# A change to a kernel

A Trainium2 kernel in raw Bass. Each change is traced through the code before it is run; then its result is given, and at the end why.

## The inputs

From the reference program:

~~~python
D_MODEL = 1024
BATCH = 1
SEQ = 512
DEPTH = 2
N_A_LAYERS = DEPTH // 2
N_B_LAYERS = DEPTH - N_A_LAYERS
CONV_WIDTH = 2 * D_MODEL
CONV_KERNEL = 31
N_HEADS = 16
QK_NOPE_DIM = 128
QK_ROPE_DIM = 64
V_HEAD_DIM = 128
KV_LORA_RANK = D_MODEL // 4
Q_LORA_RANK = D_MODEL // 2
ROPE_THETA = 10000.0
Q_BLOCK = 128
LN_EPS = 1e-5
RMS_EPS = 1e-6
MASK_VALUE = -1e30
kernel_name = "yoco_conformer_conv_mla_deepnorm"
_drawn_inputs = setup_inputs
def setup_inputs(seed: int = 0) -> dict:
    key = jax.random.key(seed)
    ks = jax.random.split(key, 20)
    f32 = jnp.float32
    beta = (8.0 * DEPTH) ** -0.25
    E = CONV_WIDTH
    HV = N_HEADS * V_HEAD_DIM
    def dense(k, shape, fan_in, scale=1.0):
        return jax.random.normal(k, shape, f32) * (scale * fan_in ** -0.5)
    def gain(k, shape):
        return 1.0 + 0.02 * jax.random.normal(k, shape, f32)
    def small(k, shape):
        return 0.02 * jax.random.normal(k, shape, f32)
    return {
        "x": jax.random.normal(ks[0], (BATCH, SEQ, D_MODEL), f32),
        "positions": jnp.broadcast_to(jnp.arange(SEQ, dtype=jnp.int32), (BATCH, SEQ)),
        "ln_g": gain(ks[1], (DEPTH, D_MODEL)),
        "ln_b": small(ks[2], (DEPTH, D_MODEL)),
        "a_w_in": dense(ks[3], (N_A_LAYERS, D_MODEL, 3 * E), D_MODEL),
        "a_b_in": small(ks[4], (N_A_LAYERS, 3 * E)),
        "a_conv_w": dense(ks[5], (N_A_LAYERS, CONV_KERNEL, E), CONV_KERNEL),
        "a_conv_b": small(ks[6], (N_A_LAYERS, E)),
        "a_norm_g": gain(ks[7], (N_A_LAYERS, E)),
        "a_norm_b": small(ks[8], (N_A_LAYERS, E)),
        "a_w_out": dense(ks[9], (N_A_LAYERS, E, D_MODEL), E, beta),
        "a_b_out": small(ks[10], (N_A_LAYERS, D_MODEL)),
        "kv_w_down": dense(ks[11], (D_MODEL, KV_LORA_RANK + QK_ROPE_DIM), D_MODEL),
        "kv_norm_g": gain(ks[12], (KV_LORA_RANK,)),
        "kv_w_uk": dense(ks[13], (KV_LORA_RANK, N_HEADS, QK_NOPE_DIM), KV_LORA_RANK),
        "kv_w_uv": dense(ks[14], (KV_LORA_RANK, N_HEADS, V_HEAD_DIM), KV_LORA_RANK),
        "b_w_in": dense(ks[15], (N_B_LAYERS, D_MODEL, Q_LORA_RANK + HV), D_MODEL),
        "b_q_norm_g": gain(ks[16], (N_B_LAYERS, Q_LORA_RANK)),
        "b_w_uq": dense(ks[17], (N_B_LAYERS, Q_LORA_RANK, N_HEADS, QK_NOPE_DIM + QK_ROPE_DIM), Q_LORA_RANK),
        "b_w_out": dense(ks[18], (N_B_LAYERS, HV, D_MODEL), HV, beta),
    }
def setup_inputs(seed=0):
    import zlib
    import numpy as np
    out = dict(_drawn_inputs(seed))
    spreads = {}
    factors = {'a_b_in': 8.0,
     'a_conv_b': 8.0,
     'a_norm_g': 8.0,
     'a_norm_b': 8.0,
     'a_b_out': 4.085,
     'kv_norm_g': 8.0,
     'b_q_norm_g': 8.0}
    for name, (base, spread) in spreads.items():
        noise = np.random.default_rng([zlib.crc32(name.encode()), seed]).standard_normal(out[name].shape)
        drawn = base * np.exp(spread * noise) if base else spread * noise
        out[name] = __import__('jax').numpy.asarray(drawn.astype(out[name].dtype))
    for name, factor in factors.items():
        out[name] = (out[name] * factor).astype(out[name].dtype)
    return out
~~~

## The kernel

This version passes the check below. Parts that the changes do not touch are left out, as marked.

~~~python
from contextlib import ExitStack
import numpy as np
import concourse.bass as bass
from concourse import mybir
F32 = mybir.dt.float32
F32R = mybir.dt.float32r
I32 = mybir.dt.int32
ALU = mybir.AluOpType
ACT = mybir.ActivationFunctionType
P = 128
BANK = 512
DEPTH = 2
D_MODEL = 1024
SEQ = 512
CONV_WIDTH = 2 * D_MODEL
TAPS = 31
PAD = TAPS - 1
N_HEADS = 16
NOPE = 128
ROPE = 64
V_DIM = 128
KV_RANK = D_MODEL // 4
Q_RANK = D_MODEL // 2
ALPHA = (2.0 * DEPTH) ** 0.25
LN_EPS = 1e-5
RMS_EPS = 1e-6
MASK_VALUE = -1e30
MAX_START = -3e38
SM_SCALE = float((NOPE + ROPE) ** -0.5)
ROPE_THETA = 10000.0
KD = D_MODEL // P
CT = CONV_WIDTH // P
RT = SEQ // P
KQ = Q_RANK // P
KV = KV_RANK // P
PAIRS = N_HEADS // 2
HALVES = D_MODEL // BANK
ROUND = 4
ROUNDS = CT // ROUND
CHUNK = KD * P
# ... lines 41 to 43 left out
LATENTS = KV + 1 + KQ
ROPE_CHUNK = LAT0 + KV
BZ0 = LAT0 + LATENTS
FIN0 = BZ0 + N_HEADS
RAW_SLOTS = 2
SLOTS = 4
RESIDENT = SLOTS
UV = 0
QR = UV + KV * 2 * V_DIM
UK = QR + KQ * 2 * ROPE
QN = UK + KV * 2 * NOPE
BUNDLE = QN + KQ * 2 * NOPE
BUNDLE_PARTS = ((UV, UK), (UK, BUNDLE))
V_BIN = 0
V_CONVB = V_BIN + 3 * CT
V_NG = V_CONVB + CT
V_NB = V_NG + CT
V_KVG = V_NB + CT
V_QG = V_KVG + KV
V_ALL = V_QG + KQ
TWO_PI = 2.0 * np.pi
PI_A = 6.28125
PI_B = float(np.float32(np.floor((TWO_PI - PI_A) * 2.0 ** 20) / 2.0 ** 20))
PI_C = float(np.float32(TWO_PI - PI_A - PI_B))
ROUNDER = 1.5 * 2.0 ** 23
PI_SAFE = 3.1415925
def wait(eng, semaphore, value):
    if not isinstance(value, int) or value > 0:
        eng.wait_ge(semaphore, value)
def trunk_kernel(nc, x, positions, ln_g, ln_b, a_w_in, a_b_in, a_conv_w, a_conv_b, a_norm_g,
# ... lines 74 to 85 left out
    with ExitStack() as ctx:
        def sem(name):
            return ctx.enter_context(nc.semaphore(name))
        place = [-(-nc.sbuf_base // 32) * 32]
        def region(words):
            at = place[0]
            place[0] = at + -(-words * 4 // 32) * 32
            assert place[0] <= nc.sbuf_usable_end
            return at
        def at(name, base, offset_words, shape, dtype=F32):
            return nc.alloc_sbuf_tensor_at(name, shape, dtype, offset=base + 4 * offset_words)
        def own(name, shape, dtype=F32):
            words = 1
            for n in shape[1:]:
                words *= n
            return at(name, region(words), 0, shape, dtype)
        TILE = SEQ
# ... lines 103 to 109 left out
        ident = own("ident", [P, P])
# ... lines 111 to 123 left out
        top = own("top", [P, RT])
        neg_top = own("neg_top", [P, RT])
        denom = own("denom", [P, RT])
        waited = own("waited", [P, RT])
        inv_denom = own("inv_denom", [P, RT])
# ... lines 129 to 182 left out
        k_hi = [at(f"k_hi{i}", reg_acc, (0 + i) * TILE, [P, SEQ], F32R) for i in range(2)]
        k_lo = [at(f"k_lo{i}", reg_acc, (2 + i) * TILE, [P, SEQ], F32R) for i in range(2)]
        q_hi = [at(f"q_hi{i}", reg_acc, (4 + i) * TILE, [P, SEQ], F32R) for i in range(2)]
        q_lo = [at(f"q_lo{i}", reg_acc, (6 + i) * TILE, [P, SEQ], F32R) for i in range(2)]
        v_hi = [at(f"v_hi{i}", reg_acc, (8 + 2 * i) * TILE, [P, RT, 2 * V_DIM], F32R) for i in range(2)]
        v_lo = [at(f"v_lo{i}", reg_acc, (12 + 2 * i) * TILE, [P, RT, 2 * V_DIM], F32R) for i in range(2)]
        qr_hi = [at(f"qr_hi{i}", reg_e, i * TILE, [P, SEQ], F32R) for i in range(2)]
        qr_lo = [at(f"qr_lo{i}", reg_e, (2 + i) * TILE, [P, SEQ], F32R) for i in range(2)]
        bundle_raw = at("bundle_raw", reg_xt, 8 * TILE, [P, BUNDLE])
        bundle_hi = [at(f"bundle_hi{i}", reg_w, i * BUNDLE, [P, BUNDLE], F32R) for i in range(2)]
        bundle_lo = [at(f"bundle_lo{i}", reg_w, (2 + i) * BUNDLE, [P, BUNDLE], F32R) for i in range(2)]
        prob_at = [0, 1, 3, 6]
        prob = at("prob", reg_xt, 8 * TILE + BUNDLE, [P, 10 * P])
        pt_hi = at("pt_hi", reg_x, 0, [P, RT, SEQ], F32R)
        pt_lo = at("pt_lo", reg_x, 4 * TILE, [P, RT, SEQ], F32R)
        fg_hi = [at(f"fg_hi{i}", reg_u, i * TILE, [P, SEQ], F32R) for i in range(4)]
        fg_lo = [at(f"fg_lo{i}", reg_u, (4 + i) * TILE, [P, SEQ], F32R) for i in range(4)]
        bank = [ctx.enter_context(nc.psum_tensor(f"bank{i}", [P, BANK], F32)) for i in range(8)]
        x_landed = [sem(f"x_landed{r}") for r in range(RT)]
        small_landed = sem("small_landed")
        w_landed = [sem(f"w_landed{i}") for i in range(RAW_SLOTS)]
        w_hi_ready, w_lo_ready, w_used = sem("w_hi_ready"), sem("w_lo_ready"), sem("w_used")
        consts_ready = sem("consts_ready")
        vec_turned, taps_turned, vec_ready = sem("vec_turned"), sem("taps_turned"), sem("vec_ready")
        taps_hi_ready, taps_lo_ready, taps_ready = sem("taps_hi_ready"), sem("taps_lo_ready"), sem("taps_ready")
# ... lines 208 to 236 left out
        scores_done, masked, neg_top_ready, exp_done, inv_ready, prob_ready = (
            sem("scores_done"), sem("masked"), sem("neg_top_ready"), sem("exp_done"),
            sem("inv_ready"), sem("prob_ready"))
        prob_turned, pt_hi_ready, pt_lo_ready, pv_done, gate_ready = (
            sem("prob_turned"), sem("pt_hi_ready"), sem("pt_lo_ready"), sem("pv_done"), sem("gate_ready"))
        ln_rows_landed = sem("ln_rows_landed")
        stored = sem("stored")
        SMALL_DMAS = 9
        MEAN_AT, VAR_AT = 4, 9
        PROJ_BANK = (7, 5, 6, 7, 5, 5, 6)
        SQUARE_STEPS = (2 * KV - 1, 2 * KV - 1 + 2 * KQ - 1)
        def landed_value(c):
            extra = 16 if isinstance(c, int) and c >= ROPE_CHUNK and (c - ROPE_CHUNK) % RAW_SLOTS == 0 else 0
            return 16 * (c // RAW_SLOTS + 1) + extra
        def heads_loop(eng, step):
            with eng.Fori(0, ROUNDS - 1) as g:
                for s in range(1, ROUND + 1):
                    step(g, s)
            for s in range(1, ROUND):
                step(ROUNDS - 1, s)
        block = ctx.enter_context(nc.Block())
        @block.sync
        def _(sp):
# ... lines 260 to 272 left out
            def raw_free(c):
                wait(sp, w_hi_ready, c - RAW_SLOTS + 1)
                wait(sp, w_lo_ready, c - RAW_SLOTS + 1)
            def load_columns(c, slot, source, column, n=P):
                sp.dma_start(w_raw[slot][:].rearrange("p (k m) -> p k m", m=P),
                             source[:, :, bass.ds(column, P)]).then_inc(w_landed[slot], 16)
            def load_value_gate(j):
                for s in range(ROUND):
                    for w in range(2):
                        raw_free(2 * ROUND * j + 2 * s + w)
                        load_columns(None, w, w_in_a, w * CONV_WIDTH + (ROUND * j + s) * P)
# ... lines 284 to 290 left out
            def load_output_a(k):
                raw_free(OUT0 + k)
                sp.dma_start(w_raw[k % 2][:], w_out_a[k]).then_inc(w_landed[k % 2], 16)
# ... lines 294 to 331 left out
            def load_bundle(p):
                wait(sp, bundle_hi_ready, 2 * p)
                wait(sp, bundle_lo_ready, 2 * p)
                for off, source in ((UK, w_uk), (UV, w_uv)):
                    sp.dma_start(bundle_raw[:, off:off + KV * 2 * NOPE].rearrange("p (k m) -> p k m", k=KV),
# ... lines 337 to 344 left out
            def swap_rotary(p):
                sp.wait_ge(proj_hi_ready, 7 * p + 3)
                for b in range(4):
                    sp.dma_start(qr_swap[32 * b:32 * b + 32, :], qr_raw[32 * (b ^ 1):32 * (b ^ 1) + 32, :]
                                 ).then_inc(q_swapped, 16)
# ... lines 350 to 385 left out
            def split_lo(c, raw, slot):
                pool.wait_ge(w_hi_ready, c + 1)
                wait(pool, w_used, c - SLOTS + 1)
                nc.gpsimd.tensor_tensor(w_lo[slot][:], w_raw[raw][:], w_hi[slot][:].bitcast(F32),
                                        ALU.subtract).then_inc(w_lo_ready, 1)
            def glu(t, slot):
                pool.wait_ge(evacuated, 2 * t + 2)
                nc.gpsimd.tensor_tensor(u[:, bass.ds(t, 1), PAD:].rearrange("p o n -> p (o n)"), val[slot][:], sig[slot][:],
                                        ALU.mult).then_inc(u_ready, 1)
            def value_gate(j):
                for s in range(ROUND):
                    t = ROUND * j + s
                    for w in range(2):
                        split_lo(2 * t + w, w, (2 * s + w) % SLOTS)
                    if not isinstance(t, int) or t > 0:
                        glu(t - 1, (s - 1) % 2)
                    if not isinstance(j, int) or j > 0:
                        if s < 2:
                            conv_matrices(j, s)
                        if s == 2:
                            conv_input_lo(j)
            def conv_matrices(j, part):
                pool.wait_ge(w_used, 2 * ROUND * j - 1)
                lo, hi = (0, TAPS // 2) if part == 0 else (TAPS // 2, TAPS)
                n = hi - lo
                taps = conv_w_hi[:, bass.ds(j * (ROUND * TAPS) - TAPS + lo, n)].bitcast(F32)
                nc.gpsimd.tensor_tensor(diag_hi[:, lo:hi, :],
                                        ident[:].unsqueeze(1).broadcast_to([P, n, P]),
                                        taps.unsqueeze(2).broadcast_to([P, n, P]),
                                        ALU.mult).then_inc(diag_hi_ready, 1)
            def conv_input_lo(j):
                pool.wait_ge(cu_hi_ready, j)
                nc.gpsimd.tensor_tensor(cu_lo[:], u[:, bass.ds(ROUND * j - 1, 1), :].rearrange("p o n -> p (o n)"),
                                        cu_hi[:].bitcast(F32), ALU.subtract).then_inc(cu_lo_ready, 1)
# ... lines 420 to 432 left out
            def rstd_of_row(n):
                pool.wait_ge(var_row_ready, n + 1)
                nc.gpsimd.tensor_scalar(rstd_row[:, 0:1], mean_var[:, 1:2], LN_EPS, None, ALU.add
                                        ).then_inc(rstd_step, 1)
                pool.wait_ge(rstd_step, n + 1)
                nc.gpsimd.tensor_tensor(rstd_row[:, 1:2], rstd_row[:, 0:1], minus_half[:], ALU.pow
                                        ).then_inc(rstd_row_ready, 1)
            def add_ln_bias(n, r, rows):
                pool.wait_ge(row_scaled, n + 1)
                nc.gpsimd.tensor_tensor(res[:, r, :], res[:, r, :], rows[:, 1, :], ALU.add
                                        ).then_inc(row_ready, 1)
# ... lines 444 to 463 left out
            def split_bundle_lo(p, slot):
                for part, (lo, hi) in enumerate(BUNDLE_PARTS):
                    pool.wait_ge(bundle_hi_ready, 2 * p + part + 1)
                    nc.gpsimd.tensor_tensor(bundle_lo[slot][:, lo:hi], bundle_raw[:, lo:hi],
                                            bundle_hi[slot][:, lo:hi].bitcast(F32), ALU.subtract
                                            ).then_inc(bundle_lo_ready, 1)
            def rotate(p, slot):
                pool.wait_ge(q_swapped, 64 * (p + 1))
                nc.gpsimd.tensor_tensor(qr_raw[:], qr_raw[:], cos[:], ALU.mult).then_inc(rope_step, 1)
                nc.gpsimd.tensor_tensor(qr_swap[:], qr_swap[:], sin[:], ALU.mult).then_inc(rope_step, 1)
                pool.wait_ge(rope_step, 2 * p + 2)
                nc.gpsimd.tensor_tensor(qr_raw[:], qr_raw[:], qr_swap[:], ALU.add).then_inc(qr_rotated, 1)
                pool.wait_ge(qr_hi_ready, p + 1)
                nc.gpsimd.tensor_tensor(qr_lo[slot][:], qr_raw[:], qr_hi[slot][:].bitcast(F32), ALU.subtract
                                        ).then_inc(qr_lo_ready, 1)
# ... lines 479 to 496 left out
        def _(act):
# ... lines 498 to 509 left out
            def split_hi(c, raw, slot, landed):
                act.wait_ge(w_landed[raw], landed)
                wait(act, w_used, c - SLOTS + 1)
                nc.scalar.activation(w_hi[slot][:], w_raw[raw][:], ACT.Copy).then_inc(w_hi_ready, 1)
            def keep_value_gate(t, s):
                wait(act, u_ready, t - 1)
                act.wait_ge(w_used, 2 * t + 1)
                nc.scalar.activation(val[s % 2][:], bank[2 * s % 4][:], ACT.Identity,
                                     bias=vec[:, bass.ds(V_BIN + t, 1)]).then_inc(evacuated, 1)
                act.wait_ge(w_used, 2 * t + 2)
                nc.scalar.activation(sig[s % 2][:], bank[(2 * s + 1) % 4][:], ACT.Sigmoid,
                                     bias=vec[:, bass.ds(V_BIN + CT + t, 1)]).then_inc(evacuated, 1)
# ... lines 522 to 535 left out
            def conv_matrices(j, part):
                if part == 0:
                    act.wait_ge(w_used, 2 * ROUND * j - 1)
                for k in range(*((0, TAPS // 2) if part == 0 else (TAPS // 2, TAPS))):
                    nc.scalar.activation(
                        diag_lo[:, k, :], ident[:], ACT.Copy,
                        scale=conv_w_lo[:, bass.ds(j * (ROUND * TAPS) - TAPS + k, 1)].bitcast(F32)
                    ).then_inc(diag_lo_ready, 1)
            def conv_input_hi(j):
                act.wait_ge(u_ready, ROUND * j)
                nc.scalar.activation(cu_hi[:], u[:, bass.ds(ROUND * j - 1, 1), :].rearrange("p o n -> p (o n)"),
                                     ACT.Copy).then_inc(cu_hi_ready, 1)
            def keep_conv(j):
                act.wait_ge(pe_conv_done, j)
                nc.scalar.activation(acc[:, bass.ds(ROUND * j - 1, 1), :].rearrange("p o n -> p (o n)"), bank[6][:],
                                     ACT.Identity, bias=vec[:, bass.ds(V_CONVB + ROUND * j - 1, 1)]
                                     ).then_inc(pe_conv_kept, 1)
# ... lines 553 to 562 left out
            def keep_z(i):
                act.wait_ge(w_used, Z0 + i + 1)
                nc.scalar.activation(z_a[:, i, :], bank[i % 4][:], ACT.Silu,
                                     bias=vec[:, V_BIN + 2 * CT + i:V_BIN + 2 * CT + i + 1]
                                     ).then_inc(evacuated, 1)
            def z_split(i):
                c = Z0 + i
                split_hi(c, c % 2, c % SLOTS, landed_value(c))
            def square(t):
                act.wait_ge(centered, t + 1)
                wait(act, vsum_done, t - 1)
                nc.scalar.activation(sq[t % 2][:], acc[:, t, :], ACT.Square).then_inc(squared, 1)
            def branch_silu(t):
                act.wait_ge(scaled, t + 1)
                nc.scalar.activation(acc[:, t, :], acc[:, t, :], ACT.Silu,
                                     bias=vec[:, V_NB + t:V_NB + t + 1], scale=vec[:, V_NG + t:V_NG + t + 1]
                                     ).then_inc(silu_done, 1)
            def branch_hi(k):
                act.wait_ge(gated, k + 1)
                nc.scalar.activation(g_hi[:, k, :], acc[:, k, :], ACT.Copy).then_inc(g_hi_ready, 1)
            SILU_AT = VAR_AT + 2
            for i in range(CT):
# ... lines 585 to 631 left out
            def keep_latent(n):
                act.wait_ge(w_used, LAT0 + n + 1)
                nc.scalar.activation(lat[:, n, :], bank[n % 4][:], ACT.Copy).then_inc(evacuated, 1)
            def keep_gate(i):
                act.wait_ge(w_used, BZ0 + i + 1)
                nc.scalar.activation(gate[:, i, :], bank[(LATENTS + i) % 4][:], ACT.Silu).then_inc(evacuated, 1)
            def latent_hi(m, out_ap, in_ap):
                act.wait_ge(lat_scaled, m + 1)
                nc.scalar.activation(out_ap, in_ap, ACT.Copy).then_inc(lat_hi_ready, 1)
            for n in range(2, LATENTS + N_HEADS):
                c = LAT0 + n
# ... lines 643 to 661 left out
            def split_bundle_hi(p, slot):
                act.wait_ge(bundle_landed, 96 * (p + 1))
                wait(act, proj_done, 7 * (p - 1))
                for lo, hi in BUNDLE_PARTS:
                    nc.scalar.activation(bundle_hi[slot][:, lo:hi], bundle_raw[:, lo:hi], ACT.Copy
                                         ).then_inc(bundle_hi_ready, 1)
            def keep_pair(p, slot):
                for half in range(2):
                    act.wait_ge(proj_done, 7 * p + half + 1)
                    nc.scalar.activation(v_hi[slot][:, 2 * half:2 * half + 2, :],
                                         bank[PROJ_BANK[half]][:].rearrange("p (t n) -> p t n", t=2), ACT.Copy
                                         ).then_inc(proj_hi_ready, 1)
                act.wait_ge(proj_done, 7 * p + 3)
                wait(act, qr_lo_ready, p)
                nc.scalar.activation(qr_raw[:], bank[PROJ_BANK[2]][:], ACT.Copy).then_inc(proj_hi_ready, 1)
            def keep_head(p, e):
                for n, tile in ((0, k_hi), (1, q_hi)):
                    act.wait_ge(proj_done, 7 * p + 3 + 2 * e + n + 1)
                    nc.scalar.activation(tile[e][:], bank[PROJ_BANK[3 + 2 * e + n]][:], ACT.Copy
                                         ).then_inc(proj_hi_ready, 1)
            def rotary_hi(p, slot):
                act.wait_ge(qr_rotated, p + 1)
                nc.scalar.activation(qr_hi[slot][:], qr_raw[:], ACT.Copy).then_inc(qr_hi_ready, 1)
            def exps(h):
                act.wait_ge(neg_top_ready, h + 1)
                for b in range(RT):
                    n = (b + 1) * P
                    block_ = prob[:, prob_at[b] * P:prob_at[b] * P + n]
                    nc.scalar.activation(block_, block_, ACT.Exp, bias=neg_top[:, b:b + 1], scale=SM_SCALE,
                                         accum_out=denom[:, b:b + 1]).then_inc(exp_done, 1)
            def transposed_hi(h):
                for b in range(RT):
                    act.wait_ge(prob_turned, RT * h + b + 1)
                    nc.scalar.activation(pt_hi[:, 0:b + 1, b * P:(b + 1) * P],
                                         bank[2 + b % 2][:, 0:(b + 1) * P].rearrange("p (k n) -> p k n", k=b + 1),
                                         ACT.Copy).then_inc(pt_hi_ready, 1)
            act.wait_ge(w_used, FIN0)
            split_bundle_hi(0, 0)
            split_bundle_hi(1, 1)
            keep_pair(0, 0)
            keep_head(0, 0)
            rotary_hi(0, 0)
            keep_head(0, 1)
            exps(0)
            keep_pair(1, 1)
            transposed_hi(0)
            def head(g, s):
                h = ROUND * g + s
# ... lines 710 to 726 left out
            for k in range(CT):
                c = FIN0 + k
                split_hi(c, c % 2, c % SLOTS, landed_value(c))
                act.wait_ge(gate_ready, k + 1)
                wait(act, w_used, c - SLOTS + 1)
                nc.scalar.activation(fg_hi[k % 4][:], gate[:, k, :], ACT.Copy).then_inc(g_hi_ready, 1)
        @block.vector
        def _(dve):
# ... lines 735 to 737 left out
            def chained(instruction):
                instruction.then_inc(table_step, 1)
                steps[0] += 1
                dve.wait_ge(table_step, steps[0])
# ... lines 742 to 753 left out
            chained(nc.vector.tensor_scalar(angle[:], angle[:], PI_SAFE, -PI_SAFE, ALU.min, ALU.max))
            nc.vector.tensor_scalar(angle[:], angle[:], freq[:, 1:2], None, ALU.mult).then_inc(angles_ready, 1)
            for q in range(2 * RT):
                r, half = q // 2, q % 2
                dve.wait_ge(xt_hi_ready, q + 1)
                cut = (slice(None), slice(4 * half, 4 * half + 4), slice(r * P, (r + 1) * P))
                nc.vector.tensor_tensor(xt_lo[cut], bank[q % 4][:].rearrange("p (k n) -> p k n", k=4),
                                        xt_hi[cut].bitcast(F32), ALU.subtract).then_inc(xt_lo_ready, 1)
                if q == 1:
                    dve.wait_ge(taps_hi_ready, 1)
                    nc.vector.tensor_copy(conv_w[:], bank[4][:, 0:CT * TAPS]).then_inc(taps_ready, 1)
                    nc.vector.tensor_tensor(conv_w_lo[:], bank[4][:, 0:CT * TAPS], conv_w_hi[:].bitcast(F32),
                                            ALU.subtract).then_inc(taps_lo_ready, 1)
            DVE_TILES = ROUND - 1
            def convolve(first, count, done):
                dve.wait_ge(u_ready, first + count)
                for k in range(TAPS):
                    for i in range(count):
# ... lines 772 to 782 left out
            def add_to_csum(t, n):
                wait(dve, csum_done, n)
                nc.vector.tensor_tensor(csum[:], csum[:], acc[:, bass.ds(t, 1), :].rearrange("p o n -> p (o n)"),
                                        ALU.add).then_inc(csum_done, 1)
            def convolve_round(j):
                convolve(ROUND * j, DVE_TILES, DVE_TILES * TAPS * j)
                for i in range(DVE_TILES):
                    dve.wait_ge(tap_done, DVE_TILES * TAPS * (j + 1) - DVE_TILES + i + 1)
                    add_to_csum(ROUND * j + i, ROUND * j - 1 + i)
                dve.wait_ge(pe_conv_kept, j)
                add_to_csum(ROUND * j - 1, ROUND * j - 1 + DVE_TILES)
# ... lines 794 to 808 left out
            for t in range(CT + 2):
# ... lines 810 to 813 left out
                if t >= 2:
                    dve.wait_ge(squared, t - 1)
                    wait(dve, vsum_done, t - 2)
                    nc.vector.tensor_tensor(vsum[:], vsum[:], sq[t % 2][:], ALU.add).then_inc(vsum_done, 1)
            stat_count = [0]
            def stat(instruction):
                instruction.then_inc(stat_step, 1)
                stat_count[0] += 1
                dve.wait_ge(stat_step, stat_count[0])
            def refined_rstd(var, std, t, rstd, ready):
                stat(nc.vector.reciprocal(rstd, std))
                stat(nc.vector.tensor_tensor(t, rstd, rstd, ALU.mult))
                stat(nc.vector.tensor_tensor(t, t, var, ALU.mult))
                stat(nc.vector.tensor_scalar(t, t, -0.5, 1.5, ALU.mult, ALU.add))
                nc.vector.tensor_tensor(rstd, rstd, t, ALU.mult).then_inc(ready, 1)
# ... lines 829 to 835 left out
            def gate_branch(t):
                dve.wait_ge(silu_done, t + 1)
                dve.wait_ge(evacuated, Z0 + t + 1)
                nc.vector.tensor_tensor(acc[:, t, :], acc[:, t, :], z_a[:, t, :], ALU.mult).then_inc(gated, 1)
            def branch_lo(t):
                dve.wait_ge(g_hi_ready, t + 1)
                nc.vector.tensor_tensor(g_lo[:, t, :], acc[:, t, :], g_hi[:, t, :].bitcast(F32), ALU.subtract
                                        ).then_inc(g_lo_ready, 1)
# ... lines 844 to 850 left out
            def row_norm(n, r, rows, scale):
                dve.wait_ge(y_done, n + 1)
                for half in range(HALVES):
                    cut = res[:, r, half * BANK:(half + 1) * BANK]
                    nc.vector.scalar_tensor_tensor(out=cut, in0=cut, scalar=scale, in1=bank[2 * r + half][:],
                                                   op0=ALU.mult, op1=ALU.add).then_inc(y_step, 1)
                wait(dve, row_scaled, n)
                for half in range(HALVES):
                    dve.wait_ge(y_step, 5 * n + half + 1)
# ... lines 860 to 864 left out
                nc.vector.tensor_scalar(res[:, r, :], res[:, r, :], mean_var[:, 0:1], rstd_row[:, 1:2],
                                        ALU.subtract, ALU.mult).then_inc(y_step, 1)
                dve.wait_ge(y_step, 5 * n + 5)
                nc.vector.tensor_tensor(res[:, r, :], res[:, r, :], rows[:, 0, :], ALU.mult
                                        ).then_inc(row_scaled, 1)
            def turned_lo(q):
                r, half = q // 2, q % 2
                cut = (slice(None), slice(4 * half, 4 * half + 4), slice(r * P, (r + 1) * P))
                dve.wait_ge(ht_hi_ready, q + 1)
                nc.vector.tensor_tensor(ht_lo[cut], bank[q][:].rearrange("p (k n) -> p k n", k=4),
                                        ht_hi[cut].bitcast(F32), ALU.subtract).then_inc(ht_lo_ready, 1)
            dve.wait_ge(res_ready, RT)
            for r in range(RT):
# ... lines 878 to 886 left out
            def b_next(instruction):
                instruction.then_inc(b_step, 1)
                bcount[0] += 1
                dve.wait_ge(b_step, bcount[0])
# ... lines 891 to 914 left out
                    nc.vector.tensor_tensor(lat[:, KV, :], lat[:, KV, :], k_swap[:], ALU.add).then_inc(lat_scaled, 1)
                    continue
                gain = V_KVG + m if m < KV else V_QG + m - KV - 1
                nc.vector.scalar_tensor_tensor(out=lat[:, m, :], in0=lat[:, m, :], scalar=vec[:, gain:gain + 1],
                                               in1=b_rstd[:, 0 if m < KV else 1, :], op0=ALU.mult, op1=ALU.mult
                                               ).then_inc(lat_scaled, 1)
            for m in range(LATENTS):
                dve.wait_ge(lat_hi_ready, m + 1)
                hi, lo = ((ckv_hi[:, m, :], ckv_lo[:, m, :]) if m < KV else (kr_hi[:], kr_lo[:]) if m == KV
                          else (cq_hi[:, m - KV - 1, :], cq_lo[:, m - KV - 1, :]))
                nc.vector.tensor_tensor(lo, lat[:, m, :], hi.bitcast(F32), ALU.subtract).then_inc(lat_lo_ready, 1)
            def mask_scores(h):
                for b in range(RT):
                    n = (b + 1) * P
                    dve.wait_ge(scores_done, RT * h + b + 1)
                    nc.vector.memset(waited[:, b:b + 1], 0.0)
                    nc.vector.tensor_tensor_reduce(prob[:, prob_at[b] * P:prob_at[b] * P + n], bank[b % 2][:, 0:n],
                                                   mask[:, SEQ - n:SEQ], 1.0, MAX_START, ALU.add, ALU.max,
                                                   top[:, b:b + 1]).then_inc(masked, 1)
                dve.wait_ge(masked, RT * h + RT)
                nc.vector.tensor_scalar(neg_top[:], top[:], -SM_SCALE, None, ALU.mult).then_inc(neg_top_ready, 1)
            def normalise(h):
                dve.wait_ge(exp_done, RT * (h + 1))
                nc.vector.reciprocal(inv_denom[:], denom[:]).then_inc(inv_ready, 1)
                dve.wait_ge(inv_ready, h + 1)
                for b in range(RT):
                    block_ = prob[:, prob_at[b] * P:(prob_at[b] + b + 1) * P]
                    nc.vector.tensor_scalar(block_, block_, inv_denom[:, b:b + 1], None, ALU.mult
                                            ).then_inc(prob_ready, 1)
            def pair_lo(p, slot):
                for half in range(2):
                    dve.wait_ge(proj_hi_ready, 7 * p + half + 1)
                    cut = (slice(None), slice(2 * half, 2 * half + 2), slice(None))
                    nc.vector.tensor_tensor(v_lo[slot][cut], bank[PROJ_BANK[half]][:].rearrange("p (t n) -> p t n", t=2),
                                            v_hi[slot][cut].bitcast(F32), ALU.subtract).then_inc(proj_lo_ready, 1)
            def head_lo(p, e):
                for n, (hi, lo) in enumerate(((k_hi, k_lo), (q_hi, q_lo))):
                    dve.wait_ge(proj_hi_ready, 7 * p + 3 + 2 * e + n + 1)
                    nc.vector.tensor_tensor(lo[e][:], bank[PROJ_BANK[3 + 2 * e + n]][:], hi[e][:].bitcast(F32),
                                            ALU.subtract).then_inc(proj_lo_ready, 1)
            def transposed_lo(h):
                for b in range(RT):
                    dve.wait_ge(pt_hi_ready, RT * h + b + 1)
                    cut = (slice(None), slice(0, b + 1), slice(b * P, (b + 1) * P))
                    nc.vector.tensor_tensor(pt_lo[cut], bank[2 + b % 2][:, 0:(b + 1) * P].rearrange(
                        "p (k n) -> p k n", k=b + 1), pt_hi[cut].bitcast(F32), ALU.subtract
                    ).then_inc(pt_lo_ready, 1)
            def gate_head(h):
                dve.wait_ge(pv_done, h + 1)
                tile = gate[:, bass.ds(h, 1), :].rearrange("p o n -> p (o n)")
                nc.vector.tensor_tensor(tile, bank[4][:], tile, ALU.mult).then_inc(gate_ready, 1)
            dve.wait_ge(consts_ready, 6)
            dve.wait_ge(w_used, FIN0)
            pair_lo(0, 0)
            head_lo(0, 0)
            head_lo(0, 1)
            mask_scores(0)
            normalise(0)
            pair_lo(1, 1)
# ... lines 974 to 1000 left out
        def _(pe):
            def product(out_ap, parts, start, stop):
                last = None
                for n, (s_hi, s_lo, m_hi, m_lo) in enumerate(parts):
                    for m, (a, b) in enumerate(((s_lo, m_hi), (s_hi, m_lo), (s_hi, m_hi))):
                        last = nc.tensor.matmul(out_ap, a, b, start=(start and n == 0 and m == 0),
                                                stop=(stop and n == len(parts) - 1 and m == 2))
                return last
            pe.wait_ge(consts_ready, 6)
            for r in range(RT):
                pe.wait_ge(x_landed[r], 16)
                for half in range(2):
                    q = 2 * r + half
                    wait(pe, xt_lo_ready, q - 3)
                    for k in range(4):
                        last = nc.tensor.transpose(bank[q % 4][:, k * P:(k + 1) * P],
                                                   x_in[:, r, (4 * half + k) * P:(4 * half + k + 1) * P], ident[:])
                    last.then_inc(x_turned, 1)
                if r == 0:
                    pe.wait_ge(small_landed, 16 * SMALL_DMAS)
                    for t in range(CT):
                        last = nc.tensor.transpose(bank[4][:, t * TAPS:(t + 1) * TAPS],
                                                   taps_raw[:, t * P:(t + 1) * P], ident[0:TAPS, 0:TAPS])
                    last.then_inc(taps_turned, 1)
                    nc.tensor.transpose(bank[5][:, 0:V_ALL], vec_raw[:], ident[0:V_ALL, 0:V_ALL]
                                        ).then_inc(vec_turned, 1)
            def columns(c, slot, out_bank, bank_free, hi, lo):
                pe.wait_ge(w_hi_ready, c + 1)
                pe.wait_ge(w_lo_ready, c + 1)
                wait(pe, evacuated, bank_free)
                parts = [(w_hi[slot][:, k * P:(k + 1) * P], w_lo[slot][:, k * P:(k + 1) * P],
                          hi[:, k, :], lo[:, k, :]) for k in range(KD)]
                product(bank[out_bank][:], parts, True, True).then_inc(w_used, 1)
            def value_gate(j):
                for s in range(ROUND):
                    for w in range(2):
                        c = 2 * ROUND * j + 2 * s + w
                        columns(c, (2 * s + w) % SLOTS, (2 * s + w) % 4, c - 3, xt_hi, xt_lo)
                    if s == 2 and (not isinstance(j, int) or j > 0):
                        convolve(j)
            def convolve(j):
                pe.wait_ge(diag_hi_ready, 2 * j)
                pe.wait_ge(diag_lo_ready, TAPS * j)
                pe.wait_ge(cu_lo_ready, j)
                pe.wait_ge(evacuated, 2 * ROUND * j)
                parts = [(diag_hi[:, k, :], diag_lo[:, k, :], cu_hi[:, k:k + SEQ], cu_lo[:, k:k + SEQ])
                         for k in range(TAPS)]
                product(bank[6][:], parts, True, True).then_inc(pe_conv_done, 1)
            pe.wait_ge(xt_lo_ready, 2 * RT)
            value_gate(0)
            with pe.Fori(1, ROUNDS) as j:
                value_gate(j)
            for i in range(CT):
                if i == 3:
                    convolve(ROUNDS)
                if i == MEAN_AT:
                    pe.wait_ge(csum_done, CT)
                    nc.tensor.matmul(bank[7][:], ones[:], csum[:], start=True, stop=True).then_inc(mean_done, 1)
                if i == VAR_AT:
                    pe.wait_ge(vsum_done, CT)
                    nc.tensor.matmul(bank[7][:], ones[:], vsum[:], start=True, stop=True).then_inc(var_done, 1)
                columns(Z0 + i, i % SLOTS, i % 4, Z0 + i - 3, xt_hi, xt_lo)
            def output_projection(c0, hi, lo, ring, banks_free):
                def tile(k, r):
                    c = c0 + k
                    cut = slice(r * P, (r + 1) * P)
                    for half in range(HALVES):
                        cols = slice(half * BANK, (half + 1) * BANK)
                        last = product(bank[2 * r + half][:],
                                       [(hi(k)[:, cut], lo(k)[:, cut], w_hi[c % SLOTS][:, cols], w_lo[c % SLOTS][:, cols])],
                                       k == 0, k == CT - 1)
                    return last
                def arrive(k):
                    pe.wait_ge(w_hi_ready, c0 + k + 1)
                    pe.wait_ge(w_lo_ready, c0 + k + 1)
                    pe.wait_ge(g_lo_ready, ring * CT + k + 1)
                for k in range(CT - RESIDENT):
                    arrive(k)
                    for r in range(RT):
                        if k == 0 and r in banks_free:
                            pe.wait_ge(*banks_free[r])
                        last = tile(k, r)
                    last.then_inc(w_used, 1)
                for r in range(RT):
                    for k in range(CT - RESIDENT, CT):
# ... lines 1086 to 1088 left out
                        if r == RT - 1 and k < CT - 1:
                            last.then_inc(w_used, 1)
                    last.then_inc(y_done, 1)
            output_projection(OUT0, lambda k: g_hi[:, k, :], lambda k: g_lo[:, k, :], 0,
                              {0: (evacuated, OUT0 - 2), 1: (evacuated, OUT0), 3: (var_ready, 1)})
            if only_a:
                return
            for q in range(2 * RT):
                r, half = q // 2, q % 2
                pe.wait_ge(row_ready, r + 1)
                for k in range(4):
                    last = nc.tensor.transpose(bank[q][:, k * P:(k + 1) * P],
                                               res[:, r, (4 * half + k) * P:(4 * half + k + 1) * P], ident[:])
                    if q == k == 0:
                        last.then_inc(w_used, 1)
                last.then_inc(h_turned, 1)
            pe.wait_ge(ht_lo_ready, 2 * RT)
            for n in range(LATENTS):
                c = LAT0 + n
                columns(c, c % SLOTS, n % 4, OUT0 + n - 3 if n >= 4 else 0, ht_hi, ht_lo)
            def gate_round(j):
                for s in range(ROUND):
                    c = BZ0 + ROUND * j + s
                    columns(c, (BZ0 + s) % SLOTS, (LATENTS + s) % 4,
                            OUT0 + LATENTS + ROUND * j + s - 3, ht_hi, ht_lo)
# ... lines 1114 to 1120 left out
            def project_pair(p, slot):
# ... lines 1122 to 1124 left out
                for half in range(2):
                    wait(pe, proj_lo_ready, 6 * p - 3 if half == 0 else 6 * p - 1)
                    for t in range(2):
                        cut = slice((2 * half + t) * P, (2 * half + t + 1) * P)
                        last = product(bank[PROJ_BANK[half]][:, t * 2 * V_DIM:(t + 1) * 2 * V_DIM],
                                       [(ckv_hi[:, k, cut], ckv_lo[:, k, cut], bh[:, cols[k]], bl[:, cols[k]])
                                        for k in range(KV)], True, True)
                    last.then_inc(proj_done, 1)
                wait(pe, proj_lo_ready, 6 * p)
                cols = [slice(QR + k * 2 * ROPE, QR + (k + 1) * 2 * ROPE) for k in range(KQ)]
                product(bank[PROJ_BANK[2]][:], [(bh[:, cols[k]], bl[:, cols[k]], cq_hi[:, k, :], cq_lo[:, k, :])
# ... lines 1136 to 1144 left out
                if e == 0:
                    pe.wait_ge(proj_lo_ready, 6 * p + 2)
                else:
                    pe.wait_ge(proj_hi_ready, 7 * p + 3)
                cols = [slice(QN + k * 2 * NOPE + e * NOPE, QN + k * 2 * NOPE + (e + 1) * NOPE) for k in range(KQ)]
                product(bank[PROJ_BANK[4 + 2 * e]][:],
                        [(bh[:, cols[k]], bl[:, cols[k]], cq_hi[:, k, :], cq_lo[:, k, :]) for k in range(KQ)],
                        True, True).then_inc(proj_done, 1)
            def scores(h, p, e, slot):
                pe.wait_ge(proj_lo_ready, 6 * p + 4 + 2 * e)
                pe.wait_ge(qr_lo_ready, p + 1)
                half = slice(e * ROPE, (e + 1) * ROPE)
                for b in range(RT):
                    n = (b + 1) * P
                    cut = slice(b * P, n)
                    wait(pe, masked, RT * h + b - 1)
                    product(bank[b % 2][:, 0:n],
                            [(q_hi[e][:, cut], q_lo[e][:, cut], k_hi[e][:, 0:n], k_lo[e][:, 0:n]),
                             (qr_hi[slot][half, cut], qr_lo[slot][half, cut], kr_hi[half, 0:n], kr_lo[half, 0:n])],
                            True, True).then_inc(scores_done, 1)
            def turn(h):
                for b in range(RT):
                    pe.wait_ge(prob_ready, RT * h + b + 1)
                    wait(pe, pt_lo_ready, RT * h + b - 1)
                    for k in range(b + 1):
                        last = nc.tensor.transpose(bank[2 + b % 2][:, k * P:(k + 1) * P],
                                                   prob[:, (prob_at[b] + k) * P:(prob_at[b] + k + 1) * P], ident[:])
                    last.then_inc(prob_turned, 1)
            def attend(h, e, slot):
                pe.wait_ge(pt_lo_ready, RT * (h + 1))
                wait(pe, gate_ready, h)
                cols = slice(e * V_DIM, (e + 1) * V_DIM)
                for k in range(RT):
                    last = product(bank[4][:, k * P:], [(v_hi[slot][:, k, cols], v_lo[slot][:, k, cols],
                                                        pt_hi[:, k, k * P:], pt_lo[:, k, k * P:])],
                                   k == 0, k == RT - 1)
                last.then_inc(pv_done, 1)
            pe.wait_ge(lat_lo_ready, LATENTS)
            pe.wait_ge(b_var_ready, 2)
# ... lines 1184 to 1208 left out
INPUTS = ["x", "positions", "ln_g", "ln_b", "a_w_in", "a_b_in", "a_conv_w", "a_conv_b", "a_norm_g",
          "a_norm_b", "a_w_out", "a_b_out", "kv_w_down", "kv_norm_g", "kv_w_uk", "kv_w_uv", "b_w_in",
          "b_q_norm_g", "b_w_uq", "b_w_out"]
def kernel(**inputs):
# ... lines 1213 to 1218 left out
    pair = _np.arange(0, ROPE, 2, dtype=_np.float32) / _np.float32(ROPE)
    table = _np.ones((P, 2), _np.float32)
    table[:, 0] = _np.tile(_np.power(_np.float32(ROPE_THETA), -pair), 4)
    table[:, 1] = _np.tile(_np.repeat(_np.array([-1.0, 1.0], _np.float32), ROPE // 2), 2)
    arrays["in_rope_freq_dram"] = table
    args = [nc.dram_tensor(name, a.shape, _mybir.dt.from_np(a.dtype), kind="ExternalInput").ap()
            for name, a in arrays.items()]
    args.append(nc.dram_tensor("out_0_dram", (1, SEQ, D_MODEL), _mybir.dt.float32, kind="ExternalOutput").ap())
# ... lines 1227 to 1229 left out
~~~

## The check

Each version is built for the chip and then run in the instruction-level simulator with its race detector on. The run must end, and the outputs must be finite and agree with the reference within bounds. A version can fail by a data race, a semaphore race, a deadlock, NaN or inf, wrong values, a read of memory that it has not written, or a refusal by the build. The simulator fills memory that was never written with NaN and refuses most reads of bytes that still belong to an earlier tile.

## Change 1, to the kernel above

~~~diff
--- before.py
+++ after.py
@@ -192,6 +192,8 @@
         bundle_hi = [at(f"bundle_hi{i}", reg_w, i * BUNDLE, [P, BUNDLE], F32R) for i in range(2)]
         bundle_lo = [at(f"bundle_lo{i}", reg_w, (2 + i) * BUNDLE, [P, BUNDLE], F32R) for i in range(2)]
         prob_at = [0, 1, 3, 6]
+        score_order = (3, 2, 1, 0)
+        turn_groups = (((3, 0),), ((2, 0), (0, 3 * P)), ((1, 0),))
         prob = at("prob", reg_xt, 8 * TILE + BUNDLE, [P, 10 * P])
         pt_hi = at("pt_hi", reg_x, 0, [P, RT, SEQ], F32R)
         pt_lo = at("pt_lo", reg_x, 4 * TILE, [P, RT, SEQ], F32R)
@@ -683,18 +685,20 @@
                 act.wait_ge(qr_rotated, p + 1)
                 nc.scalar.activation(qr_hi[slot][:], qr_raw[:], ACT.Copy).then_inc(qr_hi_ready, 1)
             def exps(h):
-                act.wait_ge(neg_top_ready, h + 1)
-                for b in range(RT):
+                for i, b in enumerate(score_order):
+                    if i % 2 == 0:
+                        act.wait_ge(neg_top_ready, 2 * h + i // 2 + 1)
                     n = (b + 1) * P
                     block_ = prob[:, prob_at[b] * P:prob_at[b] * P + n]
                     nc.scalar.activation(block_, block_, ACT.Exp, bias=neg_top[:, b:b + 1], scale=SM_SCALE,
                                          accum_out=denom[:, b:b + 1]).then_inc(exp_done, 1)
             def transposed_hi(h):
-                for b in range(RT):
-                    act.wait_ge(prob_turned, RT * h + b + 1)
-                    nc.scalar.activation(pt_hi[:, 0:b + 1, b * P:(b + 1) * P],
-                                         bank[2 + b % 2][:, 0:(b + 1) * P].rearrange("p (k n) -> p k n", k=b + 1),
-                                         ACT.Copy).then_inc(pt_hi_ready, 1)
+                for g, group in enumerate(turn_groups):
+                    act.wait_ge(prob_turned, 3 * h + g + 1)
+                    for b, first in group:
+                        nc.scalar.activation(pt_hi[:, 0:b + 1, b * P:(b + 1) * P],
+                                             bank[3 - g][:, first:first + (b + 1) * P].rearrange(
+                                                 "p (k n) -> p k n", k=b + 1), ACT.Copy).then_inc(pt_hi_ready, 1)
             act.wait_ge(w_used, FIN0)
             split_bundle_hi(0, 0)
             split_bundle_hi(1, 1)
@@ -924,23 +928,27 @@
                           else (cq_hi[:, m - KV - 1, :], cq_lo[:, m - KV - 1, :]))
                 nc.vector.tensor_tensor(lo, lat[:, m, :], hi.bitcast(F32), ALU.subtract).then_inc(lat_lo_ready, 1)
             def mask_scores(h):
-                for b in range(RT):
+                for i, b in enumerate(score_order):
                     n = (b + 1) * P
-                    dve.wait_ge(scores_done, RT * h + b + 1)
+                    dve.wait_ge(scores_done, RT * h + i + 1)
                     nc.vector.memset(waited[:, b:b + 1], 0.0)
-                    nc.vector.tensor_tensor_reduce(prob[:, prob_at[b] * P:prob_at[b] * P + n], bank[b % 2][:, 0:n],
+                    nc.vector.tensor_tensor_reduce(prob[:, prob_at[b] * P:prob_at[b] * P + n], bank[i % 2][:, 0:n],
                                                    mask[:, SEQ - n:SEQ], 1.0, MAX_START, ALU.add, ALU.max,
                                                    top[:, b:b + 1]).then_inc(masked, 1)
-                dve.wait_ge(masked, RT * h + RT)
-                nc.vector.tensor_scalar(neg_top[:], top[:], -SM_SCALE, None, ALU.mult).then_inc(neg_top_ready, 1)
+                    if i % 2 == 1:
+                        dve.wait_ge(masked, RT * h + i + 1)
+                        nc.vector.tensor_scalar(neg_top[:, b:b + 2], top[:, b:b + 2], -SM_SCALE, None, ALU.mult
+                                                ).then_inc(neg_top_ready, 1)
             def normalise(h):
-                dve.wait_ge(exp_done, RT * (h + 1))
-                nc.vector.reciprocal(inv_denom[:], denom[:]).then_inc(inv_ready, 1)
-                dve.wait_ge(inv_ready, h + 1)
-                for b in range(RT):
-                    block_ = prob[:, prob_at[b] * P:(prob_at[b] + b + 1) * P]
-                    nc.vector.tensor_scalar(block_, block_, inv_denom[:, b:b + 1], None, ALU.mult
-                                            ).then_inc(prob_ready, 1)
+                for half, blocks in enumerate(((3, 2), (0, 1))):
+                    dve.wait_ge(exp_done, RT * h + 2 * half + 2)
+                    pair = slice(min(blocks), min(blocks) + 2)
+                    nc.vector.reciprocal(inv_denom[:, pair], denom[:, pair]).then_inc(inv_ready, 1)
+                    dve.wait_ge(inv_ready, 2 * h + half + 1)
+                    for b in blocks:
+                        block_ = prob[:, prob_at[b] * P:(prob_at[b] + b + 1) * P]
+                        nc.vector.tensor_scalar(block_, block_, inv_denom[:, b:b + 1], None, ALU.mult
+                                                ).then_inc(prob_ready, 1)
             def pair_lo(p, slot):
                 for half in range(2):
                     dve.wait_ge(proj_hi_ready, 7 * p + half + 1)
@@ -953,12 +961,15 @@
                     nc.vector.tensor_tensor(lo[e][:], bank[PROJ_BANK[3 + 2 * e + n]][:], hi[e][:].bitcast(F32),
                                             ALU.subtract).then_inc(proj_lo_ready, 1)
             def transposed_lo(h):
-                for b in range(RT):
-                    dve.wait_ge(pt_hi_ready, RT * h + b + 1)
-                    cut = (slice(None), slice(0, b + 1), slice(b * P, (b + 1) * P))
-                    nc.vector.tensor_tensor(pt_lo[cut], bank[2 + b % 2][:, 0:(b + 1) * P].rearrange(
-                        "p (k n) -> p k n", k=b + 1), pt_hi[cut].bitcast(F32), ALU.subtract
-                    ).then_inc(pt_lo_ready, 1)
+                n = 0
+                for g, group in enumerate(turn_groups):
+                    n += len(group)
+                    dve.wait_ge(pt_hi_ready, RT * h + n)
+                    for b, first in group:
+                        cut = (slice(None), slice(0, b + 1), slice(b * P, (b + 1) * P))
+                        nc.vector.tensor_tensor(pt_lo[cut], bank[3 - g][:, first:first + (b + 1) * P].rearrange(
+                            "p (k n) -> p k n", k=b + 1), pt_hi[cut].bitcast(F32), ALU.subtract
+                        ).then_inc(pt_lo_ready, 1)
             def gate_head(h):
                 dve.wait_ge(pv_done, h + 1)
                 tile = gate[:, bass.ds(h, 1), :].rearrange("p o n -> p (o n)")
@@ -1154,21 +1165,26 @@
                 pe.wait_ge(proj_lo_ready, 6 * p + 4 + 2 * e)
                 pe.wait_ge(qr_lo_ready, p + 1)
                 half = slice(e * ROPE, (e + 1) * ROPE)
-                for b in range(RT):
+                for i, b in enumerate(score_order):
                     n = (b + 1) * P
                     cut = slice(b * P, n)
-                    wait(pe, masked, RT * h + b - 1)
-                    product(bank[b % 2][:, 0:n],
+                    wait(pe, masked, RT * h + i - 1)
+                    if i == 1:
+                        wait(pe, pt_lo_ready, RT * h)
+                    product(bank[i % 2][:, 0:n],
                             [(q_hi[e][:, cut], q_lo[e][:, cut], k_hi[e][:, 0:n], k_lo[e][:, 0:n]),
                              (qr_hi[slot][half, cut], qr_lo[slot][half, cut], kr_hi[half, 0:n], kr_lo[half, 0:n])],
                             True, True).then_inc(scores_done, 1)
             def turn(h):
-                for b in range(RT):
-                    pe.wait_ge(prob_ready, RT * h + b + 1)
-                    wait(pe, pt_lo_ready, RT * h + b - 1)
-                    for k in range(b + 1):
-                        last = nc.tensor.transpose(bank[2 + b % 2][:, k * P:(k + 1) * P],
-                                                   prob[:, (prob_at[b] + k) * P:(prob_at[b] + k + 1) * P], ident[:])
+                n = 0
+                for g, group in enumerate(turn_groups):
+                    for b, first in group:
+                        n += 1
+                        pe.wait_ge(prob_ready, RT * h + n)
+                        for k in range(b + 1):
+                            last = nc.tensor.transpose(bank[3 - g][:, first + k * P:first + (k + 1) * P],
+                                                       prob[:, (prob_at[b] + k) * P:(prob_at[b] + k + 1) * P],
+                                                       ident[:])
                     last.then_inc(prob_turned, 1)
             def attend(h, e, slot):
                 pe.wait_ge(pt_lo_ready, RT * (h + 1))
~~~

### Trace

1. Hunks in order.
- Tables: `score_order = (3, 2, 1, 0)`; `turn_groups` puts block 3 at column 0, then blocks 2 and 0 at columns 0 and 384, then block 1 at column 0.
- `exps`: block order reversed, `neg_top_ready` awaited twice per head.
- `transposed_hi`: three waits on `prob_turned` per head, source `bank[3 - g]`.
- `mask_scores`: reversed order, `bank[i % 2]`, two-column `neg_top` writes.
- `normalise`: two reciprocals per head over column pairs of `denom` and `inv_denom`.
- `transposed_lo`: same groups and banks, grouped waits on `pt_hi_ready`.
- `scores`: reversed order, `bank[i % 2]`, new wait on `pt_lo_ready` at i=1.
- `turn`: banks 3, 2, 1; its `pt_lo_ready` waits removed; three `prob_turned` increments per head.

2. Semaphore totals per head. `scores_done`, `masked`, `exp_done`, `prob_ready`, `pt_hi_ready` and `pt_lo_ready` stay at 4. `neg_top_ready` and `inv_ready` go from 1 to 2, and `prob_turned` from 4 to 3. Head 0: `exps` waits for `neg_top_ready` 1 and 2, and `transposed_hi` for `prob_turned` 1, 2, 3. Head 7: 15 and 16; 22, 23, 24. Head 15: 31 and 32; 46, 47, 48. `inv_ready` waits are 1 and 2, then 15 and 16, then 31 and 32. Every printed waiter of the three changed totals was rewritten.

3. Does each count name the right block? `mask_scores` at i=1 has b=2, so it writes `neg_top[:, 2:4]` after `masked` 4h+2, when blocks 3 and 2 are reduced. At i=3, b=0 gives columns 0:2 after 4h+4. `exps` runs 3, 2 after the first increment and 1, 0 after the second. `normalise` waits for `exp_done` 4h+2 and takes columns 2:4, then 4h+4 and columns 0:2. Its `prob_ready` order is 3, 2, 0, 1. `turn` counts n=1 for block 3, 2 for block 2, 3 for block 0, 4 for block 1. The orders agree.

4. Can ScalarE and VectorE now overlap on the same bytes? Blocks 3, 2, 1, 0 of `prob` occupy units 6..9, 3..5, 1..2 and 0. ScalarE exponentiates 6..9 and 3..5 while VectorE may write 1..2 and 0: disjoint. VectorE scales blocks 3 and 2 while ScalarE works on 1 and 0: also disjoint, with separate columns of `denom`. For the next head, `top` and `neg_top` are rewritten only after VectorE has passed `exp_done` 4h+4, hence after the old reads.

5. Same-engine dependences on VectorE, where the Trainium skill's Vector engine page says the pipeline drain does not make a read-after-write safe. `top` to `neg_top`: `dve.wait_ge(masked, RT * h + i + 1)`. Reciprocal to scale: `dve.wait_ge(inv_ready, 2 * h + half + 1)`. The second reciprocal writes columns 0:2 while the first pair's scaling reads 2:4. Across heads, reusing `inv_denom` follows `scores_done` of the later head, downstream of the transposes that awaited every `prob_ready`, provided `turn(h)` precedes `scores(h+1)`; that is step 6.

6. Is the new wait in `scores` a deadlock? At i=1 of head h it needs `pt_lo_ready` 4h: head 0 skips it, head 1 needs 4, head 15 needs 60. The loop body of `head` is partly left out, so the call order must come from printed dependences of the passing version. There, `scores(h)` at b=2 needed `masked` 4h+1, a write of the single `prob` buffer. Had `scores(h)` stood before `turn(h-1)`, head h-1's probabilities would be overwritten unread. So `turn(h-1)` comes first on TensorE. That old `turn(h-1)` also needed part of `transposed_lo(h-1)` for b=2 and b=3. Had VectorE placed `mask_scores(h)` before `transposed_lo(h-1)`, it would have waited for scores behind that turn, a cycle. Hence `transposed_lo(h-1)` comes before `mask_scores(h)`, and likewise `transposed_hi(h-1)` before `exps(h)` on ScalarE. The new wait therefore depends only on calls already ahead, and `turn(h-1)` itself needs only `prob_ready`.

7. Banks 0 and 1 in `scores`. i=0 writes bank 0 after `masked` 4h-1, which is i=2 of the previous head, its last reader. i=1 writes bank 1 after `masked` 4h and `pt_lo_ready` 4h, so the mask and both readers of the transposed block 1 are done. i=2 awaits 4h+1, i=3 awaits 4h+2. All match the reversed order, since the index is i and not b.

8. Bank 1 in `turn`, group 2. Its last mask reader is i=3 of the same head. The transposes wait for `prob_ready` 4h+4, issued after VectorE passed `masked` 4h+4. So that read has completed, and no bank collision arises.

9. The removed waits in `turn` guarded banks 2 and 3. The readers were `transposed_hi` and `transposed_lo` of the preceding head for b=0 and b=1, and of the same head for b=2 and b=3; now `turn` fills each bank in only one group per head, so the preceding head's readers remain. Before `turn(h)` reads anything, it needs `prob_ready` of head h, hence `scores(h)`, hence the i=1 wait on `pt_lo_ready` 4h. Each VectorE subtraction waits for ScalarE's copy, so both readers are covered. Head 0 had no such wait for its first use of either bank; VectorE's `dve.wait_ge(w_used, FIN0)` and ScalarE's in-order gate evacuations before `exps(0)` close the older use, because `prob_ready` follows `exp_done`.

10. Bank 2 holds two blocks: 0..383 and 384..511, exactly 512 fp32 columns. One increment follows both, ScalarE copies both, and VectorE awaits `pt_hi_ready` 4h+3 before reading. Groups 0 and 2 use 4h+1 and 4h+4. Does a later transpose's `first_mm` hurt the earlier one? The PSUM page says it clears bits, not data, and nothing accumulates here. Every pair of readers stays sequential per bank.

11. `pt_hi` and `pt_lo` get the same destination rectangles; `attend` still awaits all four. Could `transposed_hi(h)` overwrite while `attend(h-1)` reads? The old code relied on `attend(h-1)` preceding `turn(h)` on TensorE through `prob_turned`; the first wait `3 * h + g + 1` needs a head-h transpose, and matmuls complete in order. The order survives.

12. Bank 1 after the last head: the final `output_projection` writes it for r=0, and its `banks_free` is not printed. The projection needs `gate_ready` 16 for its last k, so `attend(15)` precedes it on TensorE, and that call waits for `pt_lo_ready` 64. Both bank 1 readers are done. `PROJ_BANK` uses only 5, 6, 7.

13. Weighing. No fault is found. Operands remain legal: VectorE and ScalarE read fp32 PSUM, and outputs are in SBUF. The riskiest new access is the block 1 transpose into bank 1, shared with scores; `prob_ready` 4h+4 closes it on entry and `wait(pe, pt_lo_ready, RT * h)` on reuse. Remaining risk is an unseen waiter on a changed total. The forecast is a pass.

Verdict before the run: it passes the check (chance of passing: 89 in 100).

### Result

The version passed the check.

## Why change 1 passed

A near version failed with a data race:

~~~text
PsumBankConflict: PSUM bank conflict (core 0): DVE READ(bank2) and the earlier Activation READ(bank2) both use PSUM bank 2, partitions 0-31, and nothing orders them: the earlier instruction is Activation instruction #393 and engine DVE is only synchronized with Activation instructions through #392.
Prior Instruction I-2124 : ACT Activation out=[dt.float32r@pt_hi_153_set:[[2048, 128], [1, 128]]] in=[dt.float32@bank2_set+384:[[512, 128], [1, 128]], 0, 1, 0] func=ActivationFunctionType.Copy  update:S[pt_hi_ready]++1
[cut]
~~~

From that version to this one:

~~~diff
--- before.py
+++ after.py
@@ -964,7 +964,7 @@
                 n = 0
                 for g, group in enumerate(turn_groups):
+                    n += len(group)
+                    dve.wait_ge(pt_hi_ready, RT * h + n)
                     for b, first in group:
-                        dve.wait_ge(pt_hi_ready, RT * h + n + 1)
-                        n += 1
                         cut = (slice(None), slice(0, b + 1), slice(b * P, (b + 1) * P))
                         nc.vector.tensor_tensor(pt_lo[cut], bank[3 - g][:, first:first + (b + 1) * P].rearrange(
~~~

The place most easily broken is bank 2. `turn_groups` now puts block 2 at column 0 and block 0 at column 384, so ScalarE makes two separate copies out of one bank before VectorE subtracts from it. VectorE must not start until both copies are done. `n += len(group)` followed by `dve.wait_ge(pt_hi_ready, RT * h + n)` ensures this: n goes 1, 3, 4, so the bank 2 group waits for 4h+3.

The near version waited `RT * h + n + 1` before each block. At block 2 that is 4h+2, so VectorE could read columns 0 to 383 while ScalarE was still copying block 0. The message names that copy, `bank2_set+384`, an update of `pt_hi_ready`, with VectorE synchronized only through #392 while the copy is #393.

The rule is in the PSUM skill page and the message alike: two engines must not access one bank and quadrant together, reads against reads and disjoint columns included. In the earlier kernel each bank held one block at a time, and `turn` waited for `pt_lo_ready` `RT * h + b - 1` before refilling it. The new version covers refilling by the wait on `pt_lo_ready` at i=1 in `scores`.

On a chip. No chip run of this version is shown, and a pass in the simulator leaves that open.

The trace in hindsight. The forecast was right. Step 10 decided it: bank 2 holds two blocks, ScalarE copies both, and VectorE waits for `pt_hi_ready` 4h+3, the line that separates this version from the near one. It treated the point briefly, and step 13 ranked the reuse of bank 1 as the riskier access. Steps 6, 11 and 12 rested partly on the left-out body of `head` and the end of the TensorE program, inferred from dependences. The pass settles, for the simulator, the doubt in step 13 about an unseen waiter on a changed total.

To carry over. When a change packs several blocks into one PSUM bank that two engines read in turn, check that the second engine waits for the first engine's last read of the whole bank, even where both only read and their columns are disjoint.
